# A change to a kernel

A Trainium2 kernel in raw Bass. Each change is traced through the code before it is run; then its result is given, and at the end why.

## The inputs

From the reference program:

~~~python
D_MODEL = 1024
BATCH = 1
SEQ = 256
DEPTH = 2
CHUNK = 64
RMS_EPS = 1e-6
CONV_WIDTH = D_MODEL // 2
SHORT_CONV_K = 3
SB_HEADS = 8
SB_HEAD_DIM = 64
SB_WIDTH = SB_HEADS * SB_HEAD_DIM
Q_BLOCK = 128
EVEN_PROJ = 3 * CONV_WIDTH + 3 * SB_WIDTH
EVEN_MIX = CONV_WIDTH + SB_WIDTH
D_INNER = 2 * D_MODEL
SSM_HEAD_DIM = 64
SSM_HEADS = D_INNER // SSM_HEAD_DIM
SSM_GROUPS = 8
SSM_HPG = SSM_HEADS // SSM_GROUPS
SSM_STATE = 128
SSM_CONV_K = 4
SSM_CONV_DIM = D_INNER + 2 * SSM_GROUPS * SSM_STATE
ODD_PROJ = D_INNER + SSM_CONV_DIM + SSM_HEADS
N_EXPERT_GROUPS = 4
EXPERTS_PER_GROUP = 8
N_EXPERTS = N_EXPERT_GROUPS * EXPERTS_PER_GROUP
TOP_K_EXPERT = 2
EXPERT_FF = 512
MOE_BLOCK = 256
kernel_name = 'hybrid_conv_stickbreak_ssd_hmoe'
~~~

The reference program's inputs, by name, type and shape:

~~~text
x: float32 [1, 256, 1024]
even_w_in: float32 [1, 1024, 3072]
even_conv_w: float32 [1, 3, 512]
even_w_out: float32 [1, 1024, 1024]
odd_in_proj: float32 [1, 1024, 6176]
odd_conv_w: float32 [1, 4, 4096]
odd_conv_b: float32 [1, 4096]
odd_dt_bias: float32 [1, 32]
odd_a_log: float32 [1, 32]
odd_d_skip: float32 [1, 32]
odd_norm_w: float32 [1, 2048]
odd_out_proj: float32 [1, 2048, 1024]
norm_mix: float32 [2, 1024]
norm_ffn: float32 [2, 1024]
router_g_w: float32 [2, 1024, 4]
router_g_b: float32 [2, 4]
router_e_w: float32 [2, 4, 1024, 8]
router_e_b: float32 [2, 4, 8]
expert_w_gate: float32 [2, 32, 1024, 512]
expert_w_up: float32 [2, 32, 1024, 512]
expert_w_down: float32 [2, 32, 512, 1024]
final_norm: float32 [1024]
~~~

## The kernel

This version passes the check below. Parts that the changes do not touch are left out, as marked.

~~~python
# ... lines 1 to 4 stand in the diff
BF16 = mybir.dt.bfloat16
I32 = mybir.dt.int32
ALU = mybir.AluOpType
ACT = mybir.ActivationFunctionType
AX = mybir.AxisListType.X
P = 128
D = 1024
KC = D // P
TT = 2
SEQ = TT * P
EVEN_UNITS = 4
ODD_UNITS = 8
HPG = 4
HD = 64
HEADS = 32
XB0, BB0, CB0 = 2048, 4096, 5120
DT0 = 6144
NE = 32
# ... lines 23 to 35 left out
ds = bass.ds
# ... lines 37 to 40 left out
class Chain:
    def __init__(self, eng, sem, base=0):
        self.eng, self.sem, self.base, self.n = eng, sem, base, 0
    def link(self, ins):
# ... lines 45 to 61 stand in the diff
conv_raw_t conv_cols
# ... lines 63 to 71 stand in the diff
""".split()
def trunk_program(nc, x, even_w_in, even_conv_w, even_w_out, odd_in_proj, odd_conv_w, odd_conv_b,
                  odd_dt_bias, odd_a_log, odd_d_skip, odd_norm_w, odd_out_proj, norm_mix, norm_ffn,
                  router_g_w, router_g_b, router_e_w, router_e_b, expert_w_gate, expert_w_up,
                  expert_w_down, final_norm, out):
    with ExitStack() as ctx:
        def sb(name, shape, dt=F32):
            return ctx.enter_context(nc.sbuf_tensor(name, shape, dt))
        def ps(name, shape):
            return ctx.enter_context(nc.psum_tensor(name, shape, F32))
        S = {n: ctx.enter_context(nc.semaphore(n)) for n in SEMS}
# ... lines 83 to 88 left out
        w_c = [w_x[:, j, :].rearrange("p (k a b) -> p k a b", k=KC, a=2) for j in range(3)]
        w_o = w_x[:, 3, :].rearrange("p (j n) -> p j n", j=2)
        w_gu.append(w_x[:, :, :].rearrange("p (g a) (k f) -> p g (a k) f", g=2, k=KC // 2))
        ident = sb("ident", [P, P])
        upper = sb("upper", [P, P])
        lower = sb("lower", [P, P])
        strict = sb("strict", [P, P])
        ones = sb("ones", [P, P])
        zero_bf = sb("zero_bf", [P, 512], BF16)
        iota = sb("iota", [P, NE])
        slot_id = sb("slot_id", [P, 1])
# ... lines 100 to 107 stand in the diff
        conv_raw = sb("conv_raw", [P, P])
        vec_raw = sb("vec_raw", [60, P])
        conv_cols = sb("conv_cols_sb", [P, P])
        vec_cols = sb("vec_cols", [P, 60])
        skip_row = sb("skip_row", [P, HEADS])
        dskip = sb("dskip", [P, 16])
        wr = sb("wr", [P, 2, KC, NG + NE])
        rbias = sb("rbias", [P, 2, NG + NE])
        dtb = sb("dtb", [P, HEADS])
        alog = sb("alog", [P, HEADS])
# ... lines 118 to 127 left out
            def take(*shape, rows=P):
                n = 1
                for k in shape:
                    n *= k
                v = arena[0:rows, at[0]:at[0] + n]
                at[0] += n
                assert at[0] <= limit, at[0]
                if len(shape) == 2:
                    v = v.rearrange("p (a b) -> p a b", a=shape[0])
                if len(shape) == 3:
                    v = v.rearrange("p (a b c) -> p a b c", a=shape[0], b=shape[1])
                return v
            return take
        take = carve(XDN)
# ... lines 142 to 144 left out
        hidS, gbS, ch = take(SEQ), take(SEQ), take(SEQ + 2)
# ... lines 146 to 148 left out
        take = carve(ARENA)
        mix1 = [take(2, SEQ) for _ in range(2)]
        ez = take(2, SEQ)
        sz = [take(2, SEQ) for _ in range(2)]
# ... lines 153 to 165 stand in the diff
        pos = take(TT, NE + QUAD)
        gates = take(TT, NE)
        mask = take(TT, NE)
# ... lines 169 to 173 left out
        PG = take(2 * SEQ, rows=NE)
        sel = take(P, rows=NE)
# ... lines 176 to 197 left out
        acc = ps("acc", [P, 4, 512])
        pa, pb, wa, wb = (ps(n, [P, 512]) for n in ("pa", "pb", "wa", "wb"))
        BANKS = [pa, pb, wa, wb]
        pa2, pb2 = (b[:, :].rearrange("p (a b) -> p a b", a=2) for b in (pa, pb))
        B_ps = pb
        o_B = pa
        XG = pb[:, :].rearrange("p (k s) -> p k s", k=KC // 2)
        o_XG = pb[:, 0:256].rearrange("p (k s) -> p k s", k=KC)
        Y_ps = wb[:, 256:512]
        GU = [b[:, 0:256].rearrange("p (g n) -> p g n", g=2) for b in (wa, pa)]
        HT_ps = wb[:, 0:P]
        w_in_e = even_w_in[0].rearrange("(p k) (b m) -> p k b m", k=KC, b=6)
        w_in_o = odd_in_proj[0].rearrange("(p k) n -> p k n", k=KC)
        w_out_e = even_w_out[0].rearrange("(a c) n -> c a n", a=2)
# ... lines 212 to 217 stand in the diff
            def chunk_even(u, c):
                blocks = (slice(1, 3), slice(0, 4, 3), slice(4, 6))[c]
                if u:
                    sp_.wait_ge((S["gc_hid"], S["gb_q"], S["k_v"])[c], u)
                sp_.dma_start(w_c[c][:, :, :, :], w_in_e[:, :, blocks, P * u:P * u + P]
                              ).then_inc((S["c0_in"], S["c1_in"], S["c2_in"])[c], 16)
            def rows_even(u):
                if u:
# ... lines 226 to 247 stand in the diff
                    sp_.wait_ge(S["dn_done" if part == 2 else "gu_done"], after + 1)
                w = (expert_w_gate, expert_w_up, expert_w_down)[part][l, ds(e, 1), :, :]
                if part < 2:
                    sp_.dma_start(w_gu[s][:, part], w.rearrange("a (p k) f -> p (a k) f", k=KC)
                                  ).then_inc((S["gu_in0"], S["gu_in1"], S["gu_in2"])[s], 16)
                else:
                    sp_.dma_start(w_dn[s][:, :, :], w.rearrange("a (j p) n -> p (a j) n", p=P)
                                  ).then_inc((S["dn_in0"], S["dn_in1"], S["dn_in2"])[s], 16)
# ... lines 256 to 288 left out
            for u in range(2, EVEN_UNITS):
                for c in range(3):
                    expert_part(0, u - 2, c)
                    chunk_even(u, c)
                rows_even(u - 1)
            rows_even(EVEN_UNITS - 1)
            expert_part(0, 2, 2)
            sp_.wait_ge(S["gc_hid"], EVEN_UNITS)
            sp_.wait_ge(S["gb_q"], EVEN_UNITS)
            expert_part(0, 2, 0)
            sp_.wait_ge(S["k_v"], EVEN_UNITS)
            sp_.wait_ge(S["oproj"], EVEN_UNITS)
# ... lines 301 to 313 stand in the diff
            expert_part(1, 2, 0)
            sp_.wait_ge(S["bc_done"], ODD_UNITS)
            sp_.wait_ge(S["oproj"], EVEN_UNITS + ODD_UNITS)
            expert_part(1, 2, 1)
            expert_part(1, 2, 2)
# ... lines 319 to 324 left out
        def _(pool):
            chain = Chain(pool, S["pool_chain"])
            nc.gpsimd.memset(ones[:, :], 1.0)
            nc.gpsimd.memset(one_c[:, :], 1.0)
# ... lines 329 to 335 stand in the diff
                           allow_small_or_imprecise_dtypes=True)
            for q in range(4):
                chain.link(nc.gpsimd.iota(slot_id[32 * q:32 * q + 32, :], pattern=[[0, 1]], base=0,
                                          channel_multiplier=1, allow_small_or_imprecise_dtypes=True))
            nc.gpsimd.affine_select(out=ident[:, :], in_=ident[:, :], compare_op=ALU.not_equal, fill=1.0,
                                    base=0, pattern=[[-1, P]], channel_multiplier=1)
            nc.gpsimd.affine_select(out=upper[:, :], in_=ones[:, :], compare_op=ALU.is_ge, fill=0.0,
                                    base=0, pattern=[[1, P]], channel_multiplier=-1)
# ... lines 344 to 356 stand in the diff
        @block.scalar
        def _(act):
# ... lines 359 to 364 stand in the diff
            act.dma_start(vec_raw[32:48, :], odd_norm_w[0].rearrange("(t c) -> t c", c=P)).then_inc(S["par_conv"], 16)
            act.dma_start(vec_raw[48:60, :], even_conv_w[0].rearrange("k (t c) -> (k t) c", c=P)).then_inc(S["par_conv"], 16)
            def late_params():
                act.dma_start(nffn[:, :, :], norm_ffn.rearrange("l (p k) -> p l k", k=KC)).then_inc(S["par_wr"], 16)
                for l in range(2):
# ... lines 370 to 374 left out
                    act.dma_start(rbias[:, l, 0:NG], router_g_b[l].partition_broadcast(P)).then_inc(S["par_wr"], 16)
                    act.dma_start(rbias[:, l, NG:], router_e_b[l].rearrange("g e -> (g e)").partition_broadcast(P)
                                  ).then_inc(S["par_wr"], 16)
                act.dma_start(dtb[:, :], odd_dt_bias[0].partition_broadcast(P)).then_inc(S["par_head"], 16)
                act.dma_start(alog[:, :], odd_a_log[0].partition_broadcast(P)).then_inc(S["par_head"], 16)
                act.dma_start(wdt[:, :, :], w_in_o[:, :, DT0:DT0 + HEADS]).then_inc(S["par_head"], 16)
                act.dma_start(skip_row[:, :], odd_d_skip[0].partition_broadcast(P)).then_inc(S["par_head"], 16)
            def norm(n, wcol):
# ... lines 383 to 393 left out
                af(hs[:, 1, :, :], h[:, 1, :].rearrange("p (q k) -> p k q", k=KC), ACT.Identity,
                   scale=st[:, 4, 1:2]).then_inc(S["hs_act"], 1)
                for b in (2, 3):
                    act.wait_ge(S["hs_t"], 4 * n + b + 1)
                    for j in range(2):
                        k = 2 * b + j
                        af(hnT[:, k, :], BANKS[b][:, 256 * j:256 * j + 256], ACT.Identity,
                           scale=wcol[:, k:k + 1]).then_inc(S["hnt_act"], 1)
            def even_c0(u):
# ... lines 403 to 405 left out
                af(hidS, pa[:, SEQ:2 * SEQ], ACT.Copy).then_inc(S["hid_copied"], 1)
            def even_c1(u):
# ... lines 408 to 410 left out
                af(gbS, pb[:, 0:SEQ], ACT.Copy).then_inc(S["gb_copied"], 1)
                af(qS[u % 2], pb[:, SEQ:2 * SEQ], ACT.Copy, scale=HD ** -0.5).then_inc(S["q_copied"], 1)
            def even_c2(u):
                act.wait_ge(S["k_v"], u + 1)
                af(kS[u % 2], pa[:, 0:SEQ], ACT.Copy).then_inc(S["kv_copied"], 1)
                af(vS[u % 2], pa2[:, 1, :].rearrange("p (t d) -> p t d", t=TT), ACT.Copy).then_inc(S["kv_copied"], 1)
            def even_attention_scores(u):
# ... lines 418 to 424 left out
                af(lS, lS, ACT.Ln, bias=one_c[:, :]).then_inc(S["z_log"], 1)
            def even_attention_weights(u):
                act.wait_ge(S["att_in"], u + 1)
                af(att, att, ACT.Exp).then_inc(S["att_exp"], 1)
            def even_attention_out(u):
                act.wait_ge(S["av_done"], u + 1)
                af(mix[u % 2][:, 1, :], wa[:, 0:SEQ], ACT.Copy).then_inc(S["av_copied"], 1)
# ... lines 432 to 437 left out
            for u in range(EVEN_UNITS):
                more = u + 1 < EVEN_UNITS
# ... lines 440 to 457 left out
            def overflow(k):
                act.wait_ge(S["ov_gu"], k + 1)
                af(o_eg, GU[0][:, 0, :], ACT.Exp, scale=-1.0).then_inc(S["ov_exp"], 1)
                act.wait_ge(S["ov_ht"], k + 1)
                af(o_hT, HT_ps, ACT.Copy).then_inc(S["ov_htc"], 1)
                act.wait_ge(S["ov_dn"], k + 1)
                af(o_y, Y_ps, ACT.Copy).then_inc(S["ov_yc"], 1)
            def moe(l):
# ... lines 466 to 469 left out
                if l:
                    act.dma_start(fnorm, final_norm.partition_broadcast(P)).then_inc(S["fnorm_in"], 16)
                af(ee[:, :, 0:5], dd[:, :, 0:5], ACT.Exp).then_inc(S["route_e"], 1)
                act.wait_ge(S["pos_t"], l + 1)
                af(PG, wa[0:NE, :], ACT.Copy).then_inc(S["pg_done"], 1)
                for e in range(NE):
                    E = NE * l + e
                    act.wait_ge(S["gu_done"], E + 1)
                    af(eg, GU[e % 2][:, 0, :], ACT.Exp, scale=-1.0).then_inc(S["gexp"], 1)
# ... lines 479 to 481 left out
                    af(hT, HT_ps, ACT.Copy).then_inc(S["ht_copied"], 1)
                    if e == OV_AT - 1:
# ... lines 484 to 487 left out
                        with act.If(k0 < k1):
                            with act.Fori(k0, k1) as k:
# ... lines 490 to 492 left out
            def sigmoid(e):
                chain.link(af(e, e, ACT.Ln, bias=one_c[:, :]))
                return af(e, e, ACT.Exp, scale=-1.0)
            def odd_z(g):
                act.wait_ge(S["z1_done"], g + 1)
                chain.link(af(ez, pa2, ACT.Exp, scale=-1.0))
# ... lines 499 to 527 stand in the diff
                af(rg, rg, ACT.Exp, scale=-0.5).then_inc(S["yguess"], 1)
            norm(2, nmix[:, 1, :])
            act.wait_ge(S["par_head"], 4 * 16)
            act.wait_ge(S["dt_pre"], 1)
            chain.link(af(dta, dtv, ACT.Abs))
            chain.link(af(dta, dta, ACT.Exp, scale=-1.0))
# ... lines 534 to 555 stand in the diff
        def _(dve):
            chain = Chain(dve, S["dve_chain"])
            v = nc.vector
            link = chain.link
            def newton(r, x, tmp):
                link(v.tensor_tensor(tmp, r, r, ALU.mult))
                link(v.tensor_tensor(tmp, tmp, x, ALU.mult))
                link(v.tensor_scalar(tmp, tmp, -0.5, 1.5, ALU.mult, ALU.add))
            def norm(n, wcol):
# ... lines 565 to 567 left out
                v.tensor_scalar(st[:, 5, :], st[:, 5, :], 1.0 / D, EPS, ALU.mult, ALU.add).then_inc(S["mean_sq"], 1)
# ... lines 569 to 573 left out
                for b in (0, 1):
                    dve.wait_ge(S["hs_t"], 4 * n + b + 1)
                    v.tensor_tensor(hnT[:, 2 * b:2 * b + 2, :], BANKS[b][:, :].rearrange("p (a b) -> p a b", a=2),
                                    wcol[:, 2 * b:2 * b + 2].unsqueeze(2).to_broadcast([P, 2, SEQ]),
                                    ALU.mult).then_inc(S["hnt_dve"], 1)
            def residual_mixer(l):
                for t in range(TT):
                    dve.wait_ge((S["oproj_t0"], S["oproj"])[t], (EVEN_UNITS, EVEN_UNITS + ODD_UNITS)[l])
                    for n in range(2):
# ... lines 583 to 593 stand in the diff
            dve.wait_ge(S["conv_raw_t"], 1)
            v.tensor_copy(conv_cols[:, :], pa[:, 0:P]).then_inc(S["conv_cols"], 1)
            v.tensor_copy(vec_cols[:, :], pa[:, P:P + 60]).then_inc(S["conv_cols"], 1)
            dve.wait_ge(S["conv_cols"], 2)
            def even_ch(u):
                dve.wait_ge(S["hid_copied"], u + 1)
                v.tensor_tensor(ch[:, 2:], pa[:, 0:SEQ], hidS, ALU.mult).then_inc(S["ch_done"], 1)
# ... lines 601 to 638 left out
            for u in range(EVEN_UNITS):
                more = u + 1 < EVEN_UNITS
# ... lines 641 to 656 left out
            def bc(a, n):
                return a.unsqueeze(2).to_broadcast([P, TT, n])
            def route(l):
# ... lines 660 to 674 left out
                v.tensor_tensor(dd[:, :, 4:5], m2.unsqueeze(2), m1.unsqueeze(2), ALU.subtract).then_inc(S["route_d"], 1)
                v.tensor_tensor(mask, oh1, oh2, ALU.add).then_inc(S["mask_done"], 1)
# ... lines 677 to 690 left out
                v.tensor_scalar(pos[:, :, 0:NE], pos[:, :, 0:NE], -1.0, None, ALU.add).then_inc(S["mask_done"], 1)
# ... lines 692 to 731 left out
            def overflow(k, l):
# ... lines 733 to 738 left out
                v.tensor_tensor(o_S, o_iota.unsqueeze(1).to_broadcast([P, TT, CAP]),
                                pos[:, :, ds(e, 1)].to_broadcast([P, TT, CAP]), ALU.is_equal).then_inc(S["ov_sel"], 1)
# ... lines 741 to 751 left out
            def moe(l):
# ... lines 753 to 782 left out
                for c in range(4):
                    dve.wait_ge(S["comb_part"], NE * (l + 1) + c + 1)
                    a = h[:, :, 256 * c:256 * c + 256]
                    v.tensor_tensor(a, a, acc[:, c, :].rearrange("p (t n) -> p t n", t=TT), ALU.add
# ... lines 787 to 789 left out
            def odd_z(g, p):
                dve.wait_ge(S["z1_exp"], g + 1)
                v.tensor_tensor(sz[p], ez, pa2, ALU.mult).then_inc(S["z1_silu"], 1)
# ... lines 793 to 799 stand in the diff
                        link(ins)
                return ins
            def odd_x_taps(g):
                dve.wait_ge(S["x1_tap"], g + 1)
                taps(pb2, [g * 2, g * 2 + 1]).then_inc(S["x1_conv"], 1)
# ... lines 805 to 817 stand in the diff
            dve.wait_ge(S["dt_raw"], 1)
            v.tensor_tensor(dtv, acc[:, 0:TT, 0:HEADS],
                            dtb[:, :].unsqueeze(1).to_broadcast([P, TT, HEADS]), ALU.add).then_inc(S["dt_pre"], 1)
            dve.wait_ge(S["dt_ln"], 1)
            link(v.scalar_tensor_tensor(dtv, dtv, 0.0, dta, ALU.max, ALU.add))
            dve.wait_ge(S["alog_exp"], 1)
# ... lines 824 to 902 stand in the diff
            dve.wait_ge(S["fnorm_in"], 16)
            for t in range(TT):
                v.scalar_tensor_tensor(y_out[:, t, :], h[:, t, :], st[:, 4, t:t + 1], fnorm,
                                       ALU.mult, ALU.mult).then_inc(S["y_ready"], 1)
        @block.tensor
        def _(pe):
            mm = nc.tensor.matmul
            def zero_acc():
                for b in range(4):
                    ins = mm(acc[:, b, :], zero_bf[:, 0:P], zero_bf[:, :], start=True, stop=True,
                             skip_group_check=True)
# ... lines 914 to 923 left out
            def by_tile(n, dst, w):
                for b in range(4):
# ... lines 926 to 929 left out
                    for k in (2 * b, 2 * b + 1):
                        for t in range(TT):
                            ins = mm(dst[t], hnT[:, k, P * t:P * t + P], w[:, k, :], start=(k == 0), stop=(k == KC - 1))
                return ins
            def project(dst, w, j, used=None):
                for k in range(KC):
                    ins = mm(dst, w[:, k, j, :], hnT[:, k, :], start=(k == 0), stop=(k == KC - 1))
                return ins
# ... lines 938 to 947 stand in the diff
            nc.tensor.transpose(pa[:, 0:P], conv_raw[:, :], ident[:, :])
            nc.tensor.transpose(pa[:, P:P + 60], vec_raw[:, :], ident[0:60, 0:60]).then_inc(S["conv_raw_t"], 1)
            zero_acc()
            pe.wait_ge(S["conv_cols"], 2)
# ... lines 952 to 954 left out
            def even_c0(u):
                pe.wait_ge(S["c0_in"], 16 * (u + 1))
# ... lines 957 to 959 left out
                project(pa[:, SEQ:], w_c[0], 1).then_inc(S["gc_hid"], 1)
            def even_c1(u):
                pe.wait_ge(S["c1_in"], 16 * (u + 1))
# ... lines 963 to 965 left out
                project(pb[:, SEQ:], w_c[1], 1).then_inc(S["gb_q"], 1)
            def even_c2(u):
                pe.wait_ge(S["c2_in"], 16 * (u + 1))
# ... lines 969 to 975 left out
            def even_scores(u):
# ... lines 977 to 981 left out
                for hh, w in enumerate((wa, wb)):
                    r = slice(HD * hh, HD * hh + HD)
                    mm(w[:, 0:SEQ], k[r, 0:P], q[r, :], start=True, stop=True)
                    mm(w[:, SEQ:SEQ + P], k[r, P:SEQ], q[r, P:SEQ], start=True, stop=True).then_inc(S["z_done"], 1)
            def even_suffix(u):
                pe.wait_ge(S["sp_done"], 2 * u + 2)
                pe.wait_ge(S["z_copied"], 2 * u + 2)
                for hh, w in enumerate((wa, wb)):
                    mm(w[:, 0:384], lower[:, :], sp[:, hh, :], start=True, stop=False, skip_group_check=True)
                    mm(w[:, P:SEQ], ones[:, :], sp[:, hh, SEQ:], start=False, stop=True,
                       skip_group_check=True).then_inc(S["r_done"], 1)
            def even_values(u):
                pe.wait_ge(S["att_done"], 2 * u + 2)
                vv = vS[u % 2]
                for hh in range(2):
# ... lines 997 to 999 left out
                    ins = mm(o[:, P:SEQ], vv[:, 1, c], att[:, hh, SEQ:], start=False, stop=True,
                             skip_group_check=True)
# ... lines 1002 to 1009 left out
            for u in range(EVEN_UNITS):
                more = u + 1 < EVEN_UNITS
# ... lines 1012 to 1021 left out
            def route(l):
# ... lines 1023 to 1026 left out
                by_tile(2 * l + 1, [acc[:, t, 0:NG + NE] for t in range(TT)], wr[:, l]).then_inc(S["logits"], 1)
# ... lines 1028 to 1032 left out
                mm(pb[:, 2 * NE:3 * NE], ones[:, :], mask[:, 1, :], start=False, stop=True).then_inc(S["ranks"], 1)
# ... lines 1034 to 1039 left out
            def rows_of(e, l):
# ... lines 1041 to 1043 left out
                mm(B_ps[:, :], sel, PG, start=True, stop=True).then_inc(S["b_done"], 1)
# ... lines 1045 to 1081 left out
            def overflow(k):
# ... lines 1083 to 1092 left out
                nc.tensor.transpose(HT_ps, o_h, ident[:, :]).then_inc(S["ov_ht"], 1)
# ... lines 1094 to 1106 left out
            def moe(l):
# ... lines 1108 to 1111 left out
                for e in range(NE):
# ... lines 1113 to 1128 left out
                    nc.tensor.transpose(HT_ps, hb, ident[:, :]).then_inc(S["ht_done"], 1)
                    if j == 0 and q and e != OV_AT:
                        combine_of(l, q - 1)
                    if e == OV_AT - 1:
# ... lines 1133 to 1138 left out
                        with pe.If(k0 < k1):
                            with pe.Fori(k0, k1) as k:
                                overflow(k)
                down_of(l, NE - 1)
                combine_of(l, NE // QUAD - 1)
# ... lines 1144 to 1189 stand in the diff
                for t in range(TT):
                    for j in range(2):
                        ins = nc.tensor.transpose(wb[:, 256 * t + P * j:256 * t + P * j + P],
                                                  xT[p][:, j, P * t:P * t + P], ident[:, :])
                ins.then_inc(S["xst_done"], 1)
            def odd_y(g):
                pe.wait_ge(S["xdt_done"], g + 1)
                for r in range(HPG):
                    o = wa[HD * (r % 2):HD * (r % 2) + HD, 256 * (r // 2):256 * (r // 2) + 256]
                    c = slice(HD * r, HD * r + HD)
                    mm(o[:, 0:P], xdt[:, 0, c], decay[:, 0, r, :], start=True, stop=True)
                    mm(o[:, P:], xdt[:, 1, c], decay[:, 1, r, :], start=True, stop=False)
                    ins = mm(o[:, P:], xw[:, c], decay[:, 2, r, :], start=False, stop=True)
                ins.then_inc(S["y_done"], 1)
            def odd_ss(g):
                pe.wait_ge(S["yz_done"], g + 1)
                for j in range(2):
                    ins = mm(wb[:, 0:SEQ], ones[:, :], sq[:, j, :], start=(j == 0), stop=(j == 1))
                ins.then_inc(S["yss_done"], 1)
# ... lines 1209 to 1221 stand in the diff
                if more:
                    odd_c1(g + 1)
                odd_y(g)
                if more:
                    odd_b(g + 1)
# ... lines 1227 to 1238 stand in the diff
        'router_g_w', 'router_g_b', 'router_e_w', 'router_e_b', 'expert_w_gate', 'expert_w_up',
        'expert_w_down', 'final_norm']
def kernel(**inputs):
    import numpy as _np
    import concourse.bacc as _bacc
    from concourse import mybir as _mybir
    from concourse.bass_utils import run_bass_kernel_spmd as _run
# ... lines 1246 to 1251 left out
    args.append(nc.dram_tensor("out_0", (1, SEQ, D), _mybir.dt.from_np(_np.dtype("float32")),
                               kind="ExternalOutput").ap())
# ... lines 1254 to 1256 left out
~~~

## The check

Each version is built for the chip and then run in the instruction-level simulator with its race detector on. The run must end, and the outputs must be finite and agree with the reference within bounds. A version can fail by a data race, a semaphore race, a deadlock, NaN or inf, wrong values, a read of memory that it has not written, or a refusal by the build. The simulator fills memory that was never written with NaN and refuses most reads of bytes that still belong to an earlier tile.

## Change 1, to the kernel above

~~~diff
--- before.py
+++ after.py
@@ -1,4 +1,4 @@
-from contextlib import ExitStack, contextmanager
+from contextlib import ExitStack
 import concourse.bass as bass
 from concourse import mybir
 F32 = mybir.dt.float32
@@ -45,17 +45,9 @@
         ins.then_inc(self.sem, 1)
         self.n += 1
         self.eng.wait_ge(self.sem, self.base + self.n)
-    @contextmanager
-    def loop(self, start, end, per):
-        first = self.base + self.n
-        with self.eng.Fori(start, end) as i:
-            self.base, self.n = (i - start) * per + first, 0
-            yield i
-            assert self.n == per, (self.n, per)
-        self.base, self.n = first + (end - start) * per, 0
 SEMS = """
 x_in0 x_in1 par_vec par_conv par_head par_row par_wr fnorm_in out_stored
-consts_pool consts_dve
+consts_pool
 c0_in c1_in c2_in wo_in
 gu_in0 gu_in1 gu_in2 dn_in0 dn_in1 dn_in2
 dve_chain act_chain pool_chain ovf_chain
@@ -63,9 +55,9 @@
 sum_sq mean_sq rstd hs_dve hs_act hs_t hnt_dve hnt_act h_part oproj_t0 y_ready
 gc_hid hid_copied ch_done gb_q gb_copied q_copied k_v kv_copied conv_done
 z_done z_copied z_log sp_done r_done att_in att_exp att_done av_done av_copied oproj
-dt_raw dt_pre dt_exp dt_ln dt_a cum_done cum_used csx_done alog_exp
+dt_raw dt_pre dt_exp dt_ln dt_a cum_done cum_used dtw_done alog_exp
 z1_done z1_exp z1_silu x1_done x1_tap x1_conv x1_exp x1_silu bc_done bc_tap bc_conv bc_exp bc_silu
-gsel_done csrow_done seg_done decay_done cb_done decay_used xst_done xdt_done y_done yz_done yss_done yms_done yguess mix1_done
+cs_copied cs_out csr_in seg_done decay_done cb_done xst_done xdt_done y_done yz_done yss_done yms_done yguess mix1_done
 logits route_d route_e mask_done ranks table_done pos_t pg_done
 prep_sel quad_sel b_done g4_done gath_done xs_done gu_done gexp h_done ht_done ht_copied dn_done y_copied comb_part
 ov_in ov_sel ov_b ov_x ov_gu ov_exp ov_h ov_ht ov_htc ov_dn ov_yc ov_done
@@ -100,8 +92,6 @@
         descend = sb("descend", [P, NE])
         one_c = sb("one_c", [P, 1])
         minus_half = sb("minus_half", [P, TT])
-        group_of = sb("group_of", [HEADS, ODD_UNITS])
-        rank_of = sb("rank_of", [HEADS, HPG])
         turned = sb("turned", [NE, NE // QUAD, 2 * QUAD - 1])
         nmix = sb("nmix", [P, 2, KC])
         nffn = sb("nffn", [P, 2, KC])
@@ -153,13 +143,13 @@
         xT = [take(2, SEQ) for _ in range(2)]
         bcT = [take(2, SEQ) for _ in range(2)]
         cv, ecv = take(2, SEQ), take(2, SEQ)
-        csx = take(2, HPG, P, rows=HEADS)
-        gsel = take(P, rows=HEADS)
+        csr = take(HPG, SEQ)
         decay = take(3, HPG, P)
         cbs = take(384)
         xdt, xw = take(TT, 256), take(256)
         yz, sq = take(2, SEQ), take(2, SEQ)
         ms, rg, rt = take(SEQ), take(SEQ), take(SEQ)
+        csT = rt[0:HEADS, :]
         dtv, dta, csn = (take(TT, HEADS) for _ in range(3))
         w0, dtw = take(HEADS), take(HEADS)
         take = carve(XDN)
@@ -212,6 +202,7 @@
         w_out_o = odd_out_proj[0].rearrange("(a c) n -> c a n", c=P)
         h_d = x[0].rearrange("(t p) d -> p t d", p=P)
         out_d = out[0].rearrange("(t p) d -> p t d", p=P)
+        cs_d = nc.dram_tensor("cs_rows", (HEADS, SEQ), F32, kind="Internal").ap()
         block = ctx.enter_context(nc.Block())
         @block.sync
         def _(sp_):
@@ -226,22 +217,23 @@
                     sp_.wait_ge(S["oproj"], u)
                 a = w_out_e[P * u:P * u + P]
                 sp_.dma_start(w_o[:, :, :], a).then_inc(S["wo_in"], 16)
-            def chunks_odd(g):
-                if not isinstance(g, int) or g:
-                    sp_.wait_ge(S["z1_done"], g)
-                sp_.dma_start(w_c[0][:, :, :, :].rearrange("p k a b -> p k (a b)"),
-                              w_in_o[:, :, ds(g * 256, 256)]).then_inc(S["c0_in"], 16)
-                if not isinstance(g, int) or g:
-                    sp_.wait_ge(S["x1_done"], g)
-                sp_.dma_start(w_c[1][:, :, :, :].rearrange("p k a b -> p k (a b)"),
-                              w_in_o[:, :, ds(g * 256 + XB0, 256)]).then_inc(S["c1_in"], 16)
-                if not isinstance(g, int) or g:
-                    sp_.wait_ge(S["bc_done"], g)
-                bc = w_in_o[:, :, BB0:DT0].rearrange("p k (a n) -> p k a n", a=2)
-                sp_.dma_start(w_c[2][:, :, :, :], bc[:, :, :, ds(g * P, P)]).then_inc(S["c2_in"], 16)
+            def chunk_odd(u, c):
+                if u:
+                    sp_.wait_ge((S["z1_done"], S["x1_done"], S["bc_done"])[c], u)
+                if c < 2:
+                    first = u * 256 + (0, XB0)[c]
+                    sp_.dma_start(w_c[c][:, :, :, :].rearrange("p k a b -> p k (a b)"),
+                                  w_in_o[:, :, first:first + 256]).then_inc((S["c0_in"], S["c1_in"])[c], 16)
+                else:
+                    bc = w_in_o[:, :, BB0:DT0].rearrange("p k (a n) -> p k a n", a=2)
+                    sp_.dma_start(w_c[2][:, :, :, :], bc[:, :, :, u * P:u * P + P]).then_inc(S["c2_in"], 16)
             def rows_odd(g):
                 sp_.wait_ge(S["oproj"], g + EVEN_UNITS)
-                sp_.dma_start(w_o[:, :, :], w_out_o[:, ds(g * 2, 2), :]).then_inc(S["wo_in"], 16)
+                sp_.dma_start(w_o[:, :, :], w_out_o[:, 2 * g:2 * g + 2, :]).then_inc(S["wo_in"], 16)
+            def decay_rows(g):
+                if g:
+                    sp_.wait_ge(S["decay_done"], g)
+                sp_.dma_start(csr, cs_d[HPG * g:HPG * g + HPG, :].partition_broadcast(P)).then_inc(S["csr_in"], 16)
             def expert_part(l, e, part, after=None):
                 s = SLOT[e]
                 if after is not None:
@@ -301,13 +293,23 @@
             expert_part(0, 2, 1)
             expert_stream(0)
             sp_.wait_ge(S["gu_done"], OV_AT + 1)
-            chunks_odd(0)
+            for c in (2, 1, 0):
+                chunk_odd(0, c)
             rows_odd(0)
-            chunks_odd(1)
-            for g in range(1, ODD_UNITS - 1):
-                rows_odd(g)
-                expert_part(1, (1, 1, 1, 0, 0, 0)[g - 1], (g - 1) % 3, (NE - 2, NE - 2, NE - 2, NE - 1, NE - 1, NE - 1)[g - 1])
-                chunks_odd(g + 1)
+            chunk_odd(1, 2)
+            sp_.wait_ge(S["cs_out"], 16)
+            decay_rows(0)
+            chunk_odd(1, 1)
+            chunk_odd(1, 0)
+            for g in range(ODD_UNITS - 1):
+                decay_rows(g + 1)
+                if g + 2 < ODD_UNITS:
+                    for c in range(3):
+                        chunk_odd(g + 2, c)
+                if g:
+                    rows_odd(g)
+                if g + 2 < ODD_UNITS:
+                    expert_part(1, (1, 1, 1, 0, 0, 0)[g], g % 3, (NE - 2, NE - 2, NE - 2, NE - 1, NE - 1, NE - 1)[g])
             rows_odd(ODD_UNITS - 1)
             sp_.wait_ge(S["z1_done"], ODD_UNITS)
             sp_.wait_ge(S["x1_done"], ODD_UNITS)
@@ -329,7 +331,6 @@
             nc.gpsimd.memset(minus_half[:, :], -0.5)
             nc.gpsimd.memset(ident[:, :], 0.0)
             nc.gpsimd.memset(zero_bf[:, :], 0.0)
-            nc.gpsimd.memset(group_of[:, :], 1.0)
             nc.gpsimd.iota(iota[:, :], pattern=[[1, NE]], base=0, channel_multiplier=0,
                            allow_small_or_imprecise_dtypes=True)
             nc.gpsimd.iota(descend[:, :], pattern=[[-1, NE]], base=NE, channel_multiplier=0,
@@ -344,13 +345,7 @@
             nc.gpsimd.affine_select(out=lower[:, :], in_=ones[:, :], compare_op=ALU.is_ge, fill=0.0,
                                     base=0, pattern=[[-1, P]], channel_multiplier=1)
             nc.gpsimd.affine_select(out=strict[:, :], in_=ones[:, :], compare_op=ALU.is_gt, fill=0.0,
-                                    base=0, pattern=[[1, P]], channel_multiplier=-1)
-            chain.link(nc.gpsimd.affine_select(out=group_of[:, :], in_=group_of[:, :], compare_op=ALU.is_ge,
-                                               fill=0.0, base=0, pattern=[[-HPG, ODD_UNITS]],
-                                               channel_multiplier=1))
-            nc.gpsimd.affine_select(out=group_of[:, :], in_=group_of[:, :], compare_op=ALU.is_ge, fill=0.0,
-                                    base=HPG - 1, pattern=[[HPG, ODD_UNITS]],
-                                    channel_multiplier=-1).then_inc(S["consts_pool"], 1)
+                                    base=0, pattern=[[1, P]], channel_multiplier=-1).then_inc(S["consts_pool"], 1)
             for n in range(NORMS):
                 pool.wait_ge(S["mean_sq"], n + 1)
                 nc.gpsimd.tensor_tensor(st[:, 4, :], st[:, 5, :], minus_half[:, :], ALU.pow).then_inc(S["rstd"], 1)
@@ -359,6 +354,7 @@
             chain = Chain(act, S["act_chain"])
             def af(*a, **k):
                 return nc.scalar.activation(*a, **k)
+            act.preload_act_table_set("natural_log_exp_and_others")
             act.dma_start(nmix[:, :, :], norm_mix.rearrange("l (p k) -> p l k", k=KC)).then_inc(S["par_vec"], 16)
             act.dma_start(conv_raw[:, :], odd_conv_w[0].rearrange("k (t c) -> (k t) c", c=P)).then_inc(S["par_conv"], 16)
             act.dma_start(vec_raw[0:32, :], odd_conv_b[0].rearrange("(t c) -> t c", c=P)).then_inc(S["par_conv"], 16)
@@ -499,29 +495,31 @@
                 sigmoid(ez).then_inc(S["z1_exp"], 1)
             def first_tap(src, tiles):
                 for j, tile in enumerate(tiles):
-                    ins = af(cv[:, j, :], src[:, j, :], ACT.Identity, scale=conv_cols[:, ds(tile + 3 * 32, 1)],
-                             bias=vec_cols[:, ds(tile, 1)])
+                    ins = af(cv[:, j, :], src[:, j, :], ACT.Identity, scale=conv_cols[:, tile + 96:tile + 97],
+                             bias=vec_cols[:, tile:tile + 1])
                 return ins
             def odd_x(g):
                 act.wait_ge(S["x1_done"], g + 1)
-                if not isinstance(g, int) or g:
-                    act.wait_ge(S["bc_silu"], g)
+                act.wait_ge(S["bc_silu"], max(g, 1))
+                if g:
+                    act.wait_ge(S["x1_silu"], g)
                 first_tap(pb2, [g * 2, g * 2 + 1]).then_inc(S["x1_tap"], 1)
                 act.wait_ge(S["x1_conv"], g + 1)
                 chain.link(af(ecv, cv, ACT.Exp, scale=-1.0))
                 sigmoid(ecv).then_inc(S["x1_exp"], 1)
+            def odd_bc_tap(g):
+                act.wait_ge(S["bc_done"], g + 1)
+                if g:
+                    act.wait_ge(S["x1_silu"], g + 1)
+                first_tap(pa2, [g + 16, g + 24]).then_inc(S["bc_tap"], 1)
             def odd_bc(g):
-                act.wait_ge(S["bc_done"], g + 1)
-                act.wait_ge(S["x1_silu"], g + 1)
-                first_tap(pa2, [g + 16, g + 24]).then_inc(S["bc_tap"], 1)
                 act.wait_ge(S["bc_conv"], g + 1)
                 chain.link(af(ecv, cv, ACT.Exp, scale=-1.0))
                 sigmoid(ecv).then_inc(S["bc_exp"], 1)
             def odd_decay(g):
                 act.wait_ge(S["seg_done"], g + 1)
                 af(decay[:, 0:2, :, :], decay[:, 0:2, :, :], ACT.Exp)
-                af(decay[:, 2, :, :], wb[:, :].rearrange("p (r l) -> p r l", r=HPG), ACT.Exp
-                   ).then_inc(S["decay_done"], 1)
+                af(decay[:, 2, :, :], csr[:, :, P:], ACT.Exp).then_inc(S["decay_done"], 1)
             def odd_rstd(g):
                 act.wait_ge(S["yms_done"], g + 1)
                 chain.link(af(rg, ms, ACT.Ln))
@@ -534,22 +532,25 @@
             af(dta, dta, ACT.Ln, bias=one_c[:, :]).then_inc(S["dt_ln"], 1)
             af(w0, alog[:, :], ACT.Exp).then_inc(S["alog_exp"], 1)
             act.wait_ge(S["cum_done"], 1)
+            af(csT[:, :], wa[0:HEADS, 0:SEQ], ACT.Copy).then_inc(S["cs_copied"], 1)
+            act.wait_ge(S["cs_copied"], 1)
+            act.dma_start(cs_d, csT[:, :]).then_inc(S["cs_out"], 16)
             act.wait_ge(S["cum_used"], 1)
             af(w0, dtw, ACT.Exp).then_inc(S["alog_exp"], 1)
+            odd_bc_tap(0)
+            odd_bc(0)
+            odd_x(0)
             odd_z(0)
-            odd_x(0)
-            odd_bc(0)
-            def odd_unit(g, more):
+            for g in range(ODD_UNITS):
+                more = g + 1 < ODD_UNITS
                 odd_decay(g)
                 if more:
                     odd_z(g + 1)
                     odd_x(g + 1)
                 odd_rstd(g)
                 if more:
+                    odd_bc_tap(g + 1)
                     odd_bc(g + 1)
-            with chain.loop(0, ODD_UNITS - 1, 7) as g:
-                odd_unit(g, True)
-            odd_unit(ODD_UNITS - 1, False)
             moe(1)
             norm(4, None)
         @block.vector
@@ -583,11 +584,9 @@
                         v.tensor_tensor(h[:, t, 512 * n:512 * n + 512], h[:, t, 512 * n:512 * n + 512],
                                         acc[:, 2 * t + n, :], ALU.add).then_inc(S["h_part"], 1)
             dve.wait_ge(S["consts_pool"], 1)
-            v.tensor_reduce(out=rank_of[:, :], in_=ident[0:HEADS, 0:HEADS].rearrange("p (g r) -> p r g", r=HPG),
-                            axis=AX, op=ALU.add).then_inc(S["consts_dve"], 1)
             for m in range(2 * QUAD - 1):
                 v.tensor_copy(turned[:, :, m:m + 1], ident[0:NE, (QUAD - 1 - m) % QUAD:NE:QUAD].unsqueeze(2))
-            v.memset(ch[:, 0:2], 0.0).then_inc(S["consts_dve"], 1)
+            v.memset(ch[:, 0:2], 0.0)
             v.memset(ov_tot[:, :], 0.0)
             v.memset(table[:, 0:1], 0).then_inc(S["ov_done"], 1)
             v.memset(cnt[:, 0:1], 0.0).then_inc(S["comb_part"], 4)
@@ -793,7 +792,7 @@
             def taps(src, tiles):
                 for m in (1, 2, 3):
                     for j, tile in enumerate(tiles):
-                        w = conv_cols[:, ds(tile + (3 - m) * 32, 1)]
+                        w = conv_cols[:, tile + 32 * (3 - m):tile + 32 * (3 - m) + 1]
                         ins = v.scalar_tensor_tensor(cv[:, j, m:], src[:, j, 0:SEQ - m], w, cv[:, j, m:],
                                                      ALU.mult, ALU.add)
                     if m < 3:
@@ -805,13 +804,12 @@
             def odd_x_silu(g, p):
                 dve.wait_ge(S["x1_exp"], g + 1)
                 v.tensor_tensor(xT[p], cv, ecv, ALU.mult).then_inc(S["x1_silu"], 1)
-            def odd_bc(g, p):
+            def odd_bc_taps(g):
                 dve.wait_ge(S["bc_tap"], g + 1)
                 taps(pa2, [g + 16, g + 24]).then_inc(S["bc_conv"], 1)
+            def odd_bc_silu(g, p):
                 dve.wait_ge(S["bc_exp"], g + 1)
                 v.tensor_tensor(bcT[p], cv, ecv, ALU.mult).then_inc(S["bc_silu"], 1)
-            def group_selector(g):
-                v.tensor_scalar(gsel, group_of[:, ds(g, 1)].to_broadcast([HEADS, P]), 1.0, None, ALU.mult).then_inc(S["gsel_done"], 1)
             dve.wait_ge(S["par_head"], 4 * 16)
             for q in range(2):
                 v.tensor_copy(dskip[64 * q:64 * q + 64, :], skip_row[64 * q:64 * q + 64, q:HEADS:2])
@@ -824,79 +822,78 @@
             link(v.tensor_tensor(dta, dtv, w0.unsqueeze(1).to_broadcast([P, TT, HEADS]), ALU.mult))
             v.tensor_scalar(dta, dta, -1.0, None, ALU.mult).then_inc(S["dt_a"], 1)
             dve.wait_ge(S["cum_done"], 1)
-            cum = pb[:, 0:TT * HEADS].rearrange("p (t n) -> p t n", t=TT)
+            cum = wb[:, 0:TT * HEADS].rearrange("p (t n) -> p t n", t=TT)
             link(v.tensor_copy(csn, cum))
-            v.tensor_tensor(dtw, pb[:, 64:96], csn[:, 0, :], ALU.subtract).then_inc(S["cum_used"], 1)
-            for b in range(2):
-                link(v.tensor_tensor(csx[:, b, :, :],
-                                     wa[0:HEADS, P * b:P * b + P].unsqueeze(1).to_broadcast([HEADS, HPG, P]),
-                                     rank_of[:, :].unsqueeze(2).to_broadcast([HEADS, HPG, P]), ALU.mult))
+            v.tensor_tensor(dtw, wb[:, 64:96], csn[:, 0, :], ALU.subtract).then_inc(S["cum_used"], 1)
             dve.wait_ge(S["alog_exp"], 2)
-            v.tensor_tensor(dtw, dtv[:, 0, :], w0, ALU.mult).then_inc(S["csx_done"], 1)
-            group_selector(0)
-            odd_z(0, 0)
+            v.tensor_tensor(dtw, dtv[:, 0, :], w0, ALU.mult).then_inc(S["dtw_done"], 1)
+            dve.wait_ge(S["dtw_done"], 1)
+            odd_bc_taps(0)
+            odd_bc_silu(0, 0)
             odd_x_taps(0)
             odd_x_silu(0, 0)
-            odd_bc(0, 0)
+            odd_z(0, 0)
             def odd_unit(g, p, more):
-                dve.wait_ge(S["csrow_done"], g + 1)
-                for b, w in enumerate((wa, wb)):
+                dve.wait_ge(S["csr_in"], 16 * (g + 1))
+                for b in range(2):
                     for r in range(HPG):
-                        ins = v.tensor_scalar(decay[:, b, r, :], w[:, P * r:P * r + P],
-                                              csn[:, b, ds(g * HPG + r, 1)], 0.0, ALU.subtract, ALU.min)
+                        n = g * HPG + r
+                        ins = v.tensor_scalar(decay[:, b, r, :], csr[:, r, P * b:P * b + P],
+                                              csn[:, b, n:n + 1], 0.0, ALU.subtract, ALU.min)
                 ins.then_inc(S["seg_done"], 1)
                 dve.wait_ge(S["cb_done"], g + 1)
-                dve.wait_ge(S["decay_done"], g + 1)
                 for c, m in ((0, True), (1, False), (2, True)):
                     a = cbs[:, P * c:P * c + P]
                     src = wa[:, P * c:P * c + P]
                     ins = v.tensor_tensor(a, src, upper[:, :], ALU.mult) if m else v.tensor_copy(a, src)
                 link(ins)
+                dve.wait_ge(S["decay_done"], g + 1)
                 def heads(c):
                     return cbs[:, P * c:P * c + P].unsqueeze(1).to_broadcast([P, HPG, P])
                 for b, c in ((0, 0), (1, 2)):
                     v.tensor_tensor(decay[:, b], decay[:, b], heads(c), ALU.mult)
                 v.tensor_tensor(decay[:, 2], decay[:, 2], heads(1), ALU.mult)
                 dve.wait_ge(S["xst_done"], g + 1)
+                hd = slice(g * HPG, g * HPG + HPG)
                 for t in range(TT):
                     v.tensor_tensor(xdt[:, t, :].rearrange("p (r d) -> p r d", r=HPG),
                                     wb[:, 256 * t:256 * t + 256].rearrange("p (r d) -> p r d", r=HPG),
-                                    dtv[:, t, ds(g * HPG, HPG)].unsqueeze(2).to_broadcast([P, HPG, HD]),
+                                    dtv[:, t, hd].unsqueeze(2).to_broadcast([P, HPG, HD]),
                                     ALU.mult)
                 v.tensor_tensor(xw.rearrange("p (r d) -> p r d", r=HPG),
                                 wb[:, 0:256].rearrange("p (r d) -> p r d", r=HPG),
-                                dtw[:, ds(g * HPG, HPG)].unsqueeze(2).to_broadcast([P, HPG, HD]),
+                                dtw[:, hd].unsqueeze(2).to_broadcast([P, HPG, HD]),
                                 ALU.mult).then_inc(S["xdt_done"], 1)
                 if more:
                     odd_z(g + 1, 1 - p)
-                    odd_x_taps(g + 1)
                 dve.wait_ge(S["y_done"], g + 1)
                 for j in range(2):
-                    ins = v.scalar_tensor_tensor(yz[:, j, :], xT[p][:, j, :], dskip[:, ds(g * 2 + j, 1)],
+                    n = 2 * g + j
+                    ins = v.scalar_tensor_tensor(yz[:, j, :], xT[p][:, j, :], dskip[:, n:n + 1],
                                                  wa[:, 256 * j:256 * j + 256], ALU.mult, ALU.add)
                 link(ins)
                 link(v.tensor_tensor(yz, yz, sz[p], ALU.mult))
                 v.tensor_tensor(sq, yz, yz, ALU.mult).then_inc(S["yz_done"], 1)
                 if more:
-                    odd_x_silu(g + 1, 1 - p)
+                    odd_x_taps(g + 1)
                 dve.wait_ge(S["yss_done"], g + 1)
                 v.tensor_scalar(ms, wb[:, 0:SEQ], 1.0 / 256, EPS, ALU.mult, ALU.add).then_inc(S["yms_done"], 1)
+                if more:
+                    odd_x_silu(g + 1, 1 - p)
+                    odd_bc_taps(g + 1)
                 dve.wait_ge(S["yguess"], g + 1)
                 newton(rg, ms, rt)
                 link(v.tensor_tensor(rg, rg, rt, ALU.mult))
                 dve.wait_ge(S["oproj"], g + EVEN_UNITS - 1)
                 for j in range(2):
-                    ins = v.scalar_tensor_tensor(mix1[p][:, j, :], yz[:, j, :], vec_cols[:, ds(g * 2 + (32 + j), 1)],
+                    n = 32 + 2 * g + j
+                    ins = v.scalar_tensor_tensor(mix1[p][:, j, :], yz[:, j, :], vec_cols[:, n:n + 1],
                                                  rg, ALU.mult, ALU.mult)
                 ins.then_inc(S["mix1_done"], 1)
                 if more:
-                    group_selector(g + 1)
-                    odd_bc(g + 1, 1 - p)
-            with chain.loop(0, (ODD_UNITS - 2) // 2, 2 * 11) as i:
-                for p in range(2):
-                    odd_unit(i * 2 + p, p, True)
-            odd_unit(ODD_UNITS - 2, 0, True)
-            odd_unit(ODD_UNITS - 1, 1, False)
+                    odd_bc_silu(g + 1, 1 - p)
+            for g in range(ODD_UNITS):
+                odd_unit(g, g % 2, g + 1 < ODD_UNITS)
             residual_mixer(1)
             moe(1)
             norm(4, None)
@@ -938,10 +935,10 @@
             def out_project(m, u):
                 pe.wait_ge(S["wo_in"], (u + 1) * 16)
                 for t in range(TT):
-                    for n in range(2):
+                    for n in range(4):
                         for j in range(2):
-                            ins = mm(acc[:, 2 * t + n, :], m[:, j, P * t:P * t + P], w_o[:, j, 512 * n:512 * n + 512],
-                                     start=False, stop=False, skip_group_check=True)
+                            ins = mm(acc[:, 2 * t + n // 2, 256 * (n % 2):256 * (n % 2) + 256], m[:, j, P * t:P * t + P],
+                                     w_o[:, j, 256 * n:256 * n + 256], start=False, stop=False, skip_group_check=True)
                     ins.then_inc((S["oproj_t0"], S["oproj"])[t], 1)
             pe.wait_ge(S["consts_pool"], 1)
             pe.wait_ge(S["par_conv"], 64)
@@ -1144,46 +1141,45 @@
             moe(0)
             def odd_c0(g):
                 pe.wait_ge(S["c0_in"], g * 16 + 16 * (EVEN_UNITS + 1))
-                if not isinstance(g, int) or g:
-                    pe.wait_ge(S["bc_silu"], g)
+                pe.wait_ge(S["bc_silu"], max(g, 1))
                 project(pa[:, 0:SEQ], w_c[0], 0)
                 project(pa[:, SEQ:], w_c[0], 1).then_inc(S["z1_done"], 1)
+            def odd_c1(g):
+                pe.wait_ge(S["c1_in"], g * 16 + 16 * (EVEN_UNITS + 1))
+                if g:
+                    pe.wait_ge(S["x1_silu"], g)
+                project(pb[:, 0:SEQ], w_c[1], 0)
+                project(pb[:, SEQ:], w_c[1], 1).then_inc(S["x1_done"], 1)
+            def odd_b(g):
+                pe.wait_ge(S["c2_in"], g * 16 + 16 * (EVEN_UNITS + 1))
+                if g:
+                    pe.wait_ge(S["z1_silu"], g + 1)
+                project(pa[:, 0:SEQ], w_c[2], 0)
+            def odd_c(g):
+                project(pa[:, SEQ:], w_c[2], 1).then_inc(S["bc_done"], 1)
             transposes(2)
             pe.wait_ge(S["par_head"], 4 * 16)
             pe.wait_ge(S["h_part"], 8)
             by_tile(2, [acc[:, t, 0:HEADS] for t in range(TT)], wdt).then_inc(S["dt_raw"], 1)
-            odd_c0(0)
+            odd_b(0)
+            odd_c(0)
             pe.wait_ge(S["dt_a"], 1)
             for t in range(TT):
-                mm(pb[:, HEADS * t:HEADS * t + HEADS], upper[:, :], dta[:, t, :], start=True, stop=True)
+                mm(wb[:, HEADS * t:HEADS * t + HEADS], upper[:, :], dta[:, t, :], start=True, stop=True)
                 mm(wa[0:HEADS, P * t:P * t + P], dta[:, t, :], upper[:, :], start=True, stop=True)
-            mm(pb[:, 64:96], ones[:, :], dta[:, 0, :], start=True, stop=True).then_inc(S["cum_done"], 1)
+            mm(wb[:, 64:96], ones[:, :], dta[:, 0, :], start=True, stop=True).then_inc(S["cum_done"], 1)
+            pe.wait_ge(S["dt_pre"], 1)
             zero_acc()
-            def odd_c1(g):
-                pe.wait_ge(S["c1_in"], g * 16 + 16 * (EVEN_UNITS + 1))
-                if not isinstance(g, int) or g:
-                    pe.wait_ge(S["x1_silu"], g)
-                else:
-                    pe.wait_ge(S["cum_used"], 1)
-                project(pb[:, 0:SEQ], w_c[1], 0)
-                project(pb[:, SEQ:], w_c[1], 1).then_inc(S["x1_done"], 1)
-            def odd_b(g):
-                pe.wait_ge(S["c2_in"], g * 16 + 16 * (EVEN_UNITS + 1))
-                pe.wait_ge(S["z1_silu"], g + 1)
-                project(pa[:, 0:SEQ], w_c[2], 0)
-            def odd_c(g):
-                project(pa[:, SEQ:], w_c[2], 1).then_inc(S["bc_done"], 1)
-            def odd_rows(g):
-                pe.wait_ge(S["gsel_done"], g + 1)
-                if not isinstance(g, int) or g:
-                    pe.wait_ge(S["mix1_done"], g)
-                for b, w in enumerate((wa, wb)):
-                    ins = mm(w[:, :], gsel, csx[:, b, :, :].rearrange("p r l -> p (r l)"), start=True, stop=True)
-                ins.then_inc(S["csrow_done"], 1)
+            odd_c1(0)
+            odd_c0(0)
             def odd_scores(g, p):
                 pe.wait_ge(S["bc_silu"], g + 1)
                 pe.wait_ge(S["x1_silu"], g + 1)
-                pe.wait_ge(S["decay_done"], g + 1)
+                if g:
+                    pe.wait_ge(S["yms_done"], g)
+                else:
+                    pe.wait_ge(S["cs_copied"], 1)
+                    pe.wait_ge(S["cum_used"], 1)
                 bt, ct = bcT[p][:, 0, :], bcT[p][:, 1, :]
                 mm(wa[:, 0:SEQ], bt[:, 0:P], ct, start=True, stop=True)
                 mm(wa[:, SEQ:384], bt[:, P:], ct[:, P:], start=True, stop=True).then_inc(S["cb_done"], 1)
@@ -1209,13 +1205,8 @@
             def odd_out(g, p):
                 pe.wait_ge(S["mix1_done"], g + 1)
                 out_project(mix1[p], g + EVEN_UNITS)
-            pe.wait_ge(S["dt_pre"], 1)
-            odd_c1(0)
-            odd_b(0)
-            odd_c(0)
-            pe.wait_ge(S["csx_done"], 1)
-            def odd_unit(g, p, more):
-                odd_rows(g)
+            for g in range(ODD_UNITS):
+                p, more = g % 2, g + 1 < ODD_UNITS
                 if more:
                     odd_c0(g + 1)
                 odd_scores(g, p)
@@ -1227,12 +1218,9 @@
                 odd_ss(g)
                 if more:
                     odd_c(g + 1)
-                odd_out(g, p)
-            with pe.Fori(0, (ODD_UNITS - 2) // 2) as i:
-                for p in range(2):
-                    odd_unit(i * 2 + p, p, True)
-            odd_unit(ODD_UNITS - 2, 0, True)
-            odd_unit(ODD_UNITS - 1, 1, False)
+                if g:
+                    odd_out(g - 1, 1 - p)
+            odd_out(ODD_UNITS - 1, (ODD_UNITS - 1) % 2)
             moe(1)
 _INS = ['x', 'even_w_in', 'even_conv_w', 'even_w_out', 'odd_in_proj', 'odd_conv_w', 'odd_conv_b',
         'odd_dt_bias', 'odd_a_log', 'odd_d_skip', 'odd_norm_w', 'odd_out_proj', 'norm_mix', 'norm_ffn',
~~~

### Trace

1. The hunks, in order.
- Imports and `Chain.loop`: the dynamic chain loop is removed.
- SEMS: `consts_dve`, `csx_done`, `gsel_done`, `csrow_done`, `decay_used` go; `dtw_done`, `cs_copied`, `cs_out`, `csr_in` come.
- Buffers: `group_of`, `rank_of`, `csx`, `gsel` go; `csr` [P,4,256] comes; `csT` is `rt[0:32]`; `cs_d` is Internal DRAM.
- Sync: `chunk_odd(u, c)` in order 2, 1, 0 for unit 0, `decay_rows`, new loop.
- Pool: `consts_pool` now rides on the `strict` select.
- Scalar: table preload, split `odd_bc_tap`/`odd_bc`, `csr` in place of `wb` in `odd_decay`, prologue now bc, x, z.
- Vector: same prologue order, `csr` segments, taps and silu moved, static unit loop.
- Tensor: `out_project` in 256-column pieces, cumulative sums in `wb`, `odd_b(0)`/`odd_c(0)` first, new waits, `odd_out` delayed by one unit.

2. Removed names. No printed line still uses `gsel`, `csx`, `rank_of` or `chain.loop`. `Chain.link` with integers waits for `base + n`, which suits fully unrolled loops. Uses in left-out lines cannot be judged. Arena space does not grow: `csr` takes 4*256 = 1024 elements where `csx` took 2*4*128 = 1024, and `gsel` is gone.

3. Pool constants. Does `consts_pool` on `strict` cover the earlier selects? Each Q7 core runs its queue in order, and an instruction completes only when all eight cores have finished, so every core has passed its share of the earlier selects. The tensor engine and vector engine wait `S["consts_pool"], 1`.

4. The path through DRAM. ACT copies `wa[0:HEADS, 0:SEQ]` to `csT` after `cum_done`, waits `cs_copied` 1, then issues the DMA with `cs_out` +16. Sync waits `cs_out` 16 before `decay_rows(0)` reads `cs_d`. Could `rt`, the same bytes as `csT`, be overwritten by `newton` while the DMA reads? Vector reaches `newton` of unit 0 only after `dve.wait_ge(S["csr_in"], 16)`, which follows `cs_out`. That alias is ordered.

5. Reuse of `csr`. `decay_rows(1)` waits `decay_done` 1. Vector's eight segment reads precede `seg_done` 1, and ACT's read of `csr[:, :, P:]` carries `decay_done`. The same holds for g = 4, and for g = 7, which waits `decay_done` 7. Closed.

6. Cumulative sums in `wb`. Vector reads columns 0 to 95 and raises `cum_used`; ACT reads `wa`. The tensor engine's next writes to `wa` and `wb` are in `odd_scores(0)`, which waits `cs_copied` 1 and `cum_used` 1. For g > 0, `yms_done` g follows the read of `wa` for `yz` and of `wb` for `ms`. The dropped `decay_done` wait guarded the old rows in `wa` and `wb`, which no longer exist.

7. `zero_acc` after `dt_pre` 1. The only vector read of the dt logits in `acc` carries `dt_pre`. `out_project` with n = 0..3 covers bank `2t + n // 2`, halves 0 and 256, all with `start=False` over zeros, so the same sums result.

8. Bank `pa`, the prologue by hand. The old program wrote z(0), then bc(0), then z(1). The new tensor queue is: `odd_b(0)`, `odd_c(0)` write bc(0) into `pa`, `bc_done` 1; cum matmuls; `odd_c1(0)` into `pb`; `odd_c0(0)` waits `bc_silu` 1 and writes z(0) over `pa`, `z1_done` 1. The pa readers of bc(0) finish before `bc_silu` 1, so that overwrite is fine.

9. Then the loop, g = 0: `if more: odd_c0(g + 1)`, that is `odd_c0(1)`. Which wait keeps z(1) from overwriting z(0) in `pa` before it is consumed? The function has two:
- `pe.wait_ge(S["c0_in"], g * 16 + 16 * (EVEN_UNITS + 1))`: 16 + 80 = 96.
- `pe.wait_ge(S["bc_silu"], max(g, 1))`: 1.
`bc_silu` reached 1 before z(0) was even written, since `odd_c0(0)` waited for the same value. It says nothing of the readers of z(0).

10. Does `c0_in` 96 order it? Sync issues `chunk_odd(1, 0)` after `sp_.wait_ge(S["z1_done"], 1)`. That is the tensor engine's own completion of z(0), not its readers. The earlier waits on that queue are `bc_done` 1, `cs_out` 16 and `x1_done` 1, all raised before z(0) is read. No path comes from `z1_exp` or `z1_silu`.

11. The readers of z(0). ACT runs `odd_bc(0)`, `odd_x(0)`, then `odd_z(0)`: `chain.link(af(ez, pa2, ACT.Exp, scale=-1.0))`. Vector, after `z1_exp` 1, runs `v.tensor_tensor(sz[p], ez, pa2, ALU.mult)`. Both read the whole of bank `pa`. `odd_x(0)` includes a vector round trip and three passes, so `odd_z(0)` may begin well after `z1_done`. Meanwhile one 1 MiB weight load suffices to let `odd_c0(1)` start. The Trainium skill states that engines are independent processors joined only by semaphores, and that a matmul write and another engine's read in one bank and quadrant collide. So this pair is unordered.

12. Middle trip, for contrast: `odd_c0(4)` waits `bc_silu` 4, that of bc(3). bc(3) entered `pa` only after `odd_b(3)` waited `z1_silu` 4, so z(3) was consumed. The last, `odd_c0(7)`, is covered alike by `bc_silu` 7. Only unit 1 is bare, because bc(0) now precedes z(0).

13. Remaining places. `pb`: `odd_c1(g + 1)` waits `x1_silu` g+1. `cv`: `odd_x` waits `bc_silu`, `odd_bc_tap` waits `x1_silu` g+1. `mix1[p]`: unit g waits `oproj` g+3, so the output of unit g-2 is done, and PE trip g-1 issued it. Sync trip g waits `z1_done`, `x1_done`, `bc_done` g+2, all raised in PE trip g with weights loaded already; `rows_odd(g)` waits `oproj` g+4, from `odd_out(g-1)` in the same trip. No cycle appears. The table preload is a call whose acceptance the printed lines do not show.

14. Weighing. The unordered write of z(1) into `pa` against the ACT and vector reads of z(0) exists on every schedule as a missing edge, and a race detector should meet it at the start of the odd layer, before any wrong value reaches an output. The forecast is a data race on PSUM bank `pa`.

Verdict before the run: it fails with a data race (chance of passing: 5 in 100).

### Result

The version failed with a data race.

~~~text
PsumBankConflict: PSUM bank conflict (core 0): PE WRITE(pa) and the earlier DVE READ(pa) both use PSUM bank 4, partitions 0-31, and nothing orders them: the earlier instruction is DVE instruction #414 and engine PE is only synchronized with DVE instructions through #406.
Prior Instruction I-2766 : DVE TensorTensor wait:S[z1_exp]>=1 out=[dt.float32@arena_set+1536:[[11520, 128], [1, 512]]] in=[dt.float32@arena_set+1024:[[11520, 128], [1, 512]], dt.float32@pa_set:[[512, 128], [1, 512]]] op=AluOpType.mult  update:S[z1_silu]++1
Current Instruction I-6758 :  PE Matmult wait:S[bc_silu]>=1 out=[dt.float32@pa_set:[[512, 128], [1, 256]]] in=[dt.float32@hnT_set:[[2048, 128], [1, 256]], dt.float32@w_x_set:[[8192, 128], [1, 128]]] start_tensor_calc=True stop_tensor_calc=False tile_size=(128, 128) tile_position=(0, 0) 
~~~

## Trying a fix

Trace steps 9 to 12 found this: PE's write is `odd_c0(1)`, whose `bc_silu` 1 reaches only DVE #406; #407 to #412 are the x taps, #413 `xT`, #414 the `sz` product reading z(0). `odd_c0` must also wait for the preceding unit's `z1_silu`.

~~~diff
--- before.py
+++ after.py
@@ -1143,4 +1143,6 @@
                 pe.wait_ge(S["c0_in"], g * 16 + 16 * (EVEN_UNITS + 1))
                 pe.wait_ge(S["bc_silu"], max(g, 1))
+                if g:
+                    pe.wait_ge(S["z1_silu"], g)
                 project(pa[:, 0:SEQ], w_c[0], 0)
                 project(pa[:, SEQ:], w_c[0], 1).then_inc(S["z1_done"], 1)
~~~

`z1_silu` 1 follows the DVE read of z(0), and through `z1_exp` 1 also ACT's read. The same wait keeps ACT's z(1) pass from overwriting `ez` early. Both engines reach z(0) in their prologues without needing z(1), so no cycle arises; later units already have this order through `odd_b`. No count or space changes. The remaining risk is a fault hidden behind this early race or in left-out lines; the other printed buffers and waits appear ordered. Chance of passing: 88 in 100.

The patched version passed the check.

The run confirms the missing edge in `odd_c0`, and that no other fault the check can see lay behind it; the patched version was not run on a chip. The patch cures the fault and keeps every part of the change. It gives up only the unordered start of z(1). From g = 2 on the wait adds no order, since `odd_b(g - 1)` already waited for the same count. For `ez` the patch was not needed: before ACT writes z(g + 1) into it, `odd_decay(g)` waits for `seg_done` g + 1, which DVE raises after its product from `ez` for z(g). No other printed place needs mending.

## Why change 1 failed

A wait protects a shared bank only if its count implies that the last readers are done. Before the change, PE wrote z(0), then bc(0) behind `z1_silu` 1 in `odd_b`, then z(1) behind `bc_silu` 1, so `bc_silu` implied that z(0) had been read. This rule comes from the code; the missing edge comes from the message.

A chip could be harmed (not run). The Trainium skill's PSUM page says a TensorE write and a VectorE read on one bank and quadrant at once raise an error and return wrong data. In this run the read came earlier.

The trace in hindsight. The forecast of a data race on `pa` was right. Steps 8 to 11 decided it, above all step 9: "`bc_silu` reached 1 before z(0) was even written".

Step 10 is false in a detail: "all raised before z(0) is read". `cs_out` rises when the DMA completes, and nothing orders that before the read of z(0). Its list also omits the `oproj` 4 of `rows_odd(0)`. Neither gives an edge from the readers, so its conclusion stands.

The recounts hold: `c0_in` 16 + 80 = 96, `oproj` g+3, a 1 MiB load. The patched version's pass settles, in the simulator, step 13's search for a cycle and its doubt about the table preload. The deciding steps 8 to 11 rested on printed lines.

To carry over. When a change reorders which result occupies a shared PSUM bank first, recheck each wait that protected the bank only through the old order, with real semaphore values for the first two units, as a clamp like `max(g, 1)` may be met twice by one increment.
